# Mixer schedule: first output tile's C·B product and decay work moved into the end of the state scan, output stages reordered, and the masked C·B buffer moved

A Trainium2 kernel in raw Bass, reviewed for correctness before it was run.

## The reference

~~~python
import jax, jax.numpy as jnp
from jax import lax
import numpy as np
D_MODEL = 1024
BATCH = 1
SEQ = 512
DEPTH = 1
CTX_LEN = 256
GRID_W = 64
D_SSD = 1024
SSD_HEAD_DIM = 64
SSD_HEADS = D_SSD // SSD_HEAD_DIM
SSD_GROUPS = 4
SSD_HPG = SSD_HEADS // SSD_GROUPS
SSD_STATE = 128
SSD_CONV = 5
SSD_CHUNK = 128
D_CONV = 1024
SC_WIDTH = 3
D_MIX = D_SSD + D_CONV
XBC_DIM = D_SSD + 2 * SSD_GROUPS * SSD_STATE
IN_COLS = D_SSD + XBC_DIM + 2 * SSD_HEADS + 3 * D_CONV
PEER_HEADS = 8
PEER_N_KEYS = 128
PEER_N_EXPERTS = PEER_N_KEYS * PEER_N_KEYS
PEER_TOPK = 16
PEER_QUERY_DIM = 256
PEER_HALF = PEER_QUERY_DIM // 2
PEER_BLOCK = 128
N_MOD = 6
EPS = 1e-6
kernel_name = "hymba_ssd_shortconv_peer_prefix_block"
def rmsnorm(x, g):
    xf = x.astype(jnp.float32)
    y = xf * lax.rsqrt(jnp.mean(xf * xf, axis=-1, keepdims=True) + EPS)
    return y.astype(x.dtype) * g
def modulate(x, shift, scale):
    return x * (1 + scale) + shift
def dwconv_centred(u, w):
    K = w.shape[0]
    p = K // 2
    L = u.shape[-2]
    up = jnp.pad(u, [(0, 0)] * (u.ndim - 2) + [(p, p), (0, 0)])
    out = up[..., 0:L, :] * w[0]
    for k in range(1, K):
        out = out + up[..., k:k + L, :] * w[k]
    return out
def conv_rows(u, w):
    b, L, C = u.shape
    rows = L // GRID_W
    return dwconv_centred(u.reshape(b, rows, GRID_W, C), w).reshape(b, L, C)
def split_proj(proj):
    o = 0
    z = proj[..., o:o + D_SSD]; o += D_SSD
    xbc = proj[..., o:o + XBC_DIM]; o += XBC_DIM
    dt = proj[..., o:o + 2 * SSD_HEADS]; o += 2 * SSD_HEADS
    g_b = proj[..., o:o + D_CONV]; o += D_CONV
    g_c = proj[..., o:o + D_CONV]; o += D_CONV
    v = proj[..., o:o + D_CONV]
    return z, xbc, dt, g_b, g_c, v
def ssd_chunk_scan(xdt, a, bm, cm, h0):
    b, L, G, R, P = xdt.shape
    N = bm.shape[-1]
    Q = SSD_CHUNK
    nc = L // Q
    xdt = xdt.reshape(b, nc, Q, G, R, P)
    a = a.reshape(b, nc, Q, G, R)
    bm = bm.reshape(b, nc, Q, G, N)
    cm = cm.reshape(b, nc, Q, G, N)
    acs = jnp.cumsum(a, axis=2)
    lower = jnp.tril(jnp.ones((Q, Q), bool))[:, :, None, None]
    seg = acs[:, :, :, None] - acs[:, :, None, :]
    decay = jnp.exp(jnp.where(lower, seg, -jnp.inf))
    cb = jnp.einsum('bclgn,bcsgn->bclsg', cm, bm)
    y_diag = jnp.einsum('bclsg,bclsgr,bcsgrp->bclgrp', cb, decay, xdt)
    to_end = jnp.exp(acs[:, :, -1:] - acs)
    states = jnp.einsum('bclgn,bclgr,bclgrp->bcgrpn', bm, to_end, xdt)
    chunk_decay = jnp.exp(acs[:, :, -1])
    def step(h, inp):
        st, dec = inp
        return h * dec[..., None, None] + st, h
    h_final, h_enter = lax.scan(step, h0, (jnp.moveaxis(states, 1, 0), jnp.moveaxis(chunk_decay, 1, 0)))
    h_enter = jnp.moveaxis(h_enter, 0, 1)
    y_off = jnp.einsum('bclgn,bcgrpn,bclgr->bclgrp', cm, h_enter, jnp.exp(acs))
    return (y_diag + y_off).reshape(b, L, G, R, P), h_final
def ssd_prepare(xbc, dt_raw, conv_fn, conv_w, conv_b, dt_bias, a_log):
    xbc = jax.nn.silu(conv_fn(xbc, conv_w) + conv_b).astype(jnp.float32)
    b, L, _ = xbc.shape
    gn = SSD_GROUPS * SSD_STATE
    xs = xbc[..., :D_SSD].reshape(b, L, SSD_GROUPS, SSD_HPG, SSD_HEAD_DIM)
    bm = xbc[..., D_SSD:D_SSD + gn].reshape(b, L, SSD_GROUPS, SSD_STATE)
    cm = xbc[..., D_SSD + gn:].reshape(b, L, SSD_GROUPS, SSD_STATE)
    dt = jax.nn.softplus(dt_raw.astype(jnp.float32).reshape(b, L, 2, SSD_HEADS) + dt_bias.astype(jnp.float32))
    dt = dt.reshape(b, L, 2, SSD_GROUPS, SSD_HPG)
    a = dt * (-jnp.exp(a_log.astype(jnp.float32))).reshape(2, SSD_GROUPS, SSD_HPG)
    return xs, bm, cm, dt, a
def ssd_direction(xs, bm, cm, dt, a, h0, reverse):
    xdt = xs * dt[..., None]
    if reverse:
        xdt, a, bm, cm = jnp.flip(xdt, 1), jnp.flip(a, 1), jnp.flip(bm, 1), jnp.flip(cm, 1)
    y, h = ssd_chunk_scan(xdt, a, bm, cm, h0)
    if reverse:
        y = jnp.flip(y, 1)
    return y, h
def ssd_bidirectional(xs, bm, cm, dt, a, h0_fwd, h0_bwd):
    y_f, h_f = ssd_direction(xs, bm, cm, dt[:, :, 0], a[:, :, 0], h0_fwd, False)
    y_b, h_b = ssd_direction(xs, bm, cm, dt[:, :, 1], a[:, :, 1], h0_bwd, True)
    return y_f + y_b, h_f, h_b
def ssd_output(y, xs, z, d_skip, norm_g):
    b, L = y.shape[:2]
    y = y + d_skip.astype(jnp.float32).reshape(SSD_GROUPS, SSD_HPG)[..., None] * xs
    y = y.reshape(b, L, D_SSD) * jax.nn.silu(z.astype(jnp.float32))
    yg = y.reshape(b, L, SSD_GROUPS, D_SSD // SSD_GROUPS)
    yg = yg * lax.rsqrt(jnp.mean(yg * yg, axis=-1, keepdims=True) + EPS)
    return yg.reshape(b, L, D_SSD).astype(z.dtype) * norm_g
def shortconv_branch(g_b, g_c, v, conv_fn, w, norm_g):
    return rmsnorm(g_b * conv_fn(g_c * v, w), norm_g)
def token_mixer(h_lat, h_ctx, w_in, ssd_conv_w, ssd_conv_b, dt_bias, a_log, d_skip, ssd_norm_g,
                sc_conv_w, sc_norm_g, w_out, with_ctx_out):
    b = h_lat.shape[0]
    z_l, xbc_l, dt_l, gb_l, gc_l, v_l = split_proj(h_lat @ w_in)
    z_c, xbc_c, dt_c, gb_c, gc_c, v_c = split_proj(h_ctx @ w_in)
    xs_c, bm_c, cm_c, dtd_c, a_c = ssd_prepare(xbc_c, dt_c, dwconv_centred, ssd_conv_w, ssd_conv_b, dt_bias, a_log)
    h0 = jnp.zeros((b, SSD_GROUPS, SSD_HPG, SSD_HEAD_DIM, SSD_STATE), jnp.float32)
    y_c, hc_f, hc_b = ssd_bidirectional(xs_c, bm_c, cm_c, dtd_c, a_c, h0, h0)
    xs_l, bm_l, cm_l, dtd_l, a_l = ssd_prepare(xbc_l, dt_l, conv_rows, ssd_conv_w, ssd_conv_b, dt_bias, a_log)
    y_l, _, _ = ssd_bidirectional(xs_l, bm_l, cm_l, dtd_l, a_l, hc_f, hc_b)
    out_l = jnp.concatenate([ssd_output(y_l, xs_l, z_l, d_skip, ssd_norm_g),
                             shortconv_branch(gb_l, gc_l, v_l, conv_rows, sc_conv_w, sc_norm_g)], axis=-1) @ w_out
    out_c = None
    if with_ctx_out:
        out_c = jnp.concatenate([ssd_output(y_c, xs_c, z_c, d_skip, ssd_norm_g),
                                 shortconv_branch(gb_c, gc_c, v_c, dwconv_centred, sc_conv_w, sc_norm_g)], axis=-1) @ w_out
    return out_l, out_c
def peer(h, w_q, keys, u_tab, v_tab):
    b, L, D = h.shape
    tok = h.reshape(-1, PEER_BLOCK, D)
    def block(xb):
        T = xb.shape[0]
        q = (xb @ w_q).reshape(T, PEER_HEADS, 2, PEER_HALF)
        s = jnp.einsum('thpd,hpnd->thpn', q, keys).astype(jnp.float32)
        sv, si = lax.top_k(s, PEER_TOPK)
        cand = (sv[:, :, 0, :, None] + sv[:, :, 1, None, :]).reshape(T, PEER_HEADS, PEER_TOPK * PEER_TOPK)
        cv, ci = lax.top_k(cand, PEER_TOPK)
        i1 = jnp.take_along_axis(si[:, :, 0], ci // PEER_TOPK, axis=-1)
        i2 = jnp.take_along_axis(si[:, :, 1], ci % PEER_TOPK, axis=-1)
        eid = i1 * PEER_N_KEYS + i2
        g = jax.nn.softmax(cv, axis=-1).astype(xb.dtype)
        u = jnp.take(u_tab, eid, axis=0)
        act = jax.nn.gelu(jnp.einsum('thkd,td->thk', u, xb))
        return jnp.einsum('thk,thkd->td', g * act, jnp.take(v_tab, eid, axis=0))
    return lax.map(block, tok).reshape(b, L, D)
def setup_inputs(seed: int = 0) -> dict:
    key = jax.random.key(seed)
    ks = jax.random.split(key, 24)
    nrm = lambda k, shape, s: jax.random.normal(k, shape, jnp.float32) * s
    gain = lambda k, n: 1.0 + nrm(k, (DEPTH, n), 0.05)
    u = jax.random.uniform(ks[10], (DEPTH, 2, SSD_HEADS), jnp.float32)
    dt0 = jnp.exp(u * (np.log(0.1) - np.log(0.001)) + np.log(0.001)).astype(jnp.float32)
    dt_bias = dt0 + jnp.log(-jnp.expm1(-dt0))
    a_log = jnp.log(jax.random.uniform(ks[11], (DEPTH, 2, SSD_HEADS), jnp.float32, 1.0, 16.0))
    return {
        'x': nrm(ks[0], (BATCH, SEQ, D_MODEL), 1.0),
        'c': nrm(ks[1], (BATCH, D_MODEL), 1.0),
        'ctx': nrm(ks[2], (BATCH, CTX_LEN, D_MODEL), 1.0),
        'c_ctx': nrm(ks[3], (D_MODEL,), 1.0),
        'w_ada': nrm(ks[4], (DEPTH, D_MODEL, N_MOD * D_MODEL), 0.5 * D_MODEL ** -0.5),
        'b_ada': nrm(ks[5], (DEPTH, N_MOD * D_MODEL), 0.02),
        'g_pre_mix': gain(ks[6], D_MODEL),
        'g_post_mix': gain(ks[7], D_MODEL),
        'g_pre_ffn': gain(ks[8], D_MODEL),
        'g_post_ffn': gain(ks[9], D_MODEL),
        'w_in': nrm(ks[12], (DEPTH, D_MODEL, IN_COLS), D_MODEL ** -0.5),
        'ssd_conv_w': nrm(ks[13], (DEPTH, SSD_CONV, XBC_DIM), SSD_CONV ** -0.5),
        'ssd_conv_b': nrm(ks[14], (DEPTH, XBC_DIM), 0.02),
        'ssd_dt_bias': dt_bias,
        'ssd_a_log': a_log,
        'ssd_d': 1.0 + nrm(ks[15], (DEPTH, SSD_HEADS), 0.1),
        'ssd_norm_g': gain(ks[16], D_SSD),
        'sc_conv_w': nrm(ks[17], (DEPTH, SC_WIDTH, D_CONV), SC_WIDTH ** -0.5),
        'sc_norm_g': gain(ks[18], D_CONV),
        'w_out': nrm(ks[19], (DEPTH, D_MIX, D_MODEL), D_MIX ** -0.5),
        'peer_w_q': nrm(ks[20], (DEPTH, D_MODEL, PEER_HEADS * PEER_QUERY_DIM), D_MODEL ** -0.5),
        'peer_keys': nrm(ks[21], (DEPTH, PEER_HEADS, 2, PEER_N_KEYS, PEER_HALF), PEER_HALF ** -0.5),
        'peer_u': nrm(ks[22], (DEPTH, PEER_N_EXPERTS, D_MODEL), D_MODEL ** -0.5),
        'peer_v': nrm(ks[23], (DEPTH, PEER_N_EXPERTS, D_MODEL), D_MODEL ** -0.5),
    }
def reference(x, c, ctx, c_ctx, w_ada, b_ada, g_pre_mix, g_post_mix, g_pre_ffn, g_post_ffn,
              w_in, ssd_conv_w, ssd_conv_b, ssd_dt_bias, ssd_a_log, ssd_d, ssd_norm_g,
              sc_conv_w, sc_norm_g, w_out, peer_w_q, peer_keys, peer_u, peer_v):
    x_lat, x_ctx = x, ctx
    for layer in range(DEPTH):
        last = layer == DEPTH - 1
        mod_l = (jax.nn.silu(c) @ w_ada[layer] + b_ada[layer])[:, None, :]
        mod_c = jax.nn.silu(c_ctx) @ w_ada[layer] + b_ada[layer]
        sh1_l, sc1_l, gt1_l, sh2_l, sc2_l, gt2_l = jnp.split(mod_l, N_MOD, axis=-1)
        sh1_c, sc1_c, gt1_c, sh2_c, sc2_c, gt2_c = jnp.split(mod_c, N_MOD, axis=-1)
        h_l = modulate(rmsnorm(x_lat, g_pre_mix[layer]), sh1_l, sc1_l)
        h_c = modulate(rmsnorm(x_ctx, g_pre_mix[layer]), sh1_c, sc1_c)
        mix_l, mix_c = token_mixer(h_l, h_c, w_in[layer], ssd_conv_w[layer], ssd_conv_b[layer],
                                   ssd_dt_bias[layer], ssd_a_log[layer], ssd_d[layer], ssd_norm_g[layer],
                                   sc_conv_w[layer], sc_norm_g[layer], w_out[layer], not last)
        x_lat = x_lat + gt1_l * rmsnorm(mix_l, g_post_mix[layer])
        h2_l = modulate(rmsnorm(x_lat, g_pre_ffn[layer]), sh2_l, sc2_l)
        x_lat = x_lat + gt2_l * rmsnorm(peer(h2_l, peer_w_q[layer], peer_keys[layer], peer_u[layer], peer_v[layer]),
                                        g_post_ffn[layer])
        if not last:
            x_ctx = x_ctx + gt1_c * rmsnorm(mix_c, g_post_mix[layer])
            h2_c = modulate(rmsnorm(x_ctx, g_pre_ffn[layer]), sh2_c, sc2_c)
            x_ctx = x_ctx + gt2_c * rmsnorm(peer(h2_c, peer_w_q[layer], peer_keys[layer], peer_u[layer], peer_v[layer]),
                                            g_post_ffn[layer])
    return x_lat
_drawn_inputs = setup_inputs
def setup_inputs(seed=0):
    import zlib
    import numpy as np
    out = dict(_drawn_inputs(seed))
    spreads = {}
    factors = {'g_post_ffn': 3.797}
    for name, (base, spread) in spreads.items():
        noise = np.random.default_rng([zlib.crc32(name.encode()), seed]).standard_normal(out[name].shape)
        drawn = base * np.exp(spread * noise) if base else spread * noise
        out[name] = __import__('jax').numpy.asarray(drawn.astype(out[name].dtype))
    for name, factor in factors.items():
        out[name] = (out[name] * factor).astype(out[name].dtype)
    return out
~~~

## The kernel before

This version passed the check below.

Parts that the change does not touch are left out, as marked.

~~~python
from contextlib import ExitStack
import concourse.bass as bass
from concourse import mybir
F32 = mybir.dt.float32
U32 = mybir.dt.uint32
ALU = mybir.AluOpType
ACT = mybir.ActivationFunctionType
AX = mybir.AxisListType.X
P = 128
EPS = 1e-6
KB = 256
CONV_K, SC_K = 5, 3
TOP = 16
NBANK = 8
GRID = 64
TINY = -3.0e38
def build(nc, x, ctx_in, rows_a, rows_b, w_ada, w_in, w_dt, conv_w, dt_bias, a_log, d_skip, w_out, w_q, keys,
          uv_tab, out):
    SEQ, D = x.shape[1], x.shape[2]
    CTX = ctx_in.shape[1]
    KD = D // P
    LT, CT = SEQ // P, CTX // P
    NT = LT + CT
    HEADS = dt_bias.shape[2]
    XBC = conv_w.shape[2]
    NXB = XBC // P
    NX = D // P
    NG = (NXB - NX) // 2
    HPG = HEADS // NG
    HD = D // HEADS
    GW = HPG * HD
    NCTX = NX + NG
    NQ, NKEYS = keys.shape[1], keys.shape[2]
    PH = NQ // 2
    NE = PH * TOP
    WCOL = 256
    T_XBC = D // WCOL
    T_GB = T_XBC + XBC // WCOL
    T_GC, T_V = T_GB + D // WCOL, T_GB + 2 * D // WCOL
    WRING = 4
    NA = LT // 2
    HS = NA * P
    halves = (range(NA), range(NA, LT))
    SETUP = ["rowsA", ("ada1", 0), "rowsB", ("hT", 0), ("hT", 1), ("ada1", 1), ("ada1T", 0), ("hT", 2), ("hT", 3),
             ("ada1", 2), ("ada1T", 1), ("hT", 4), ("hT", 5), ("ada1", 3), ("ada1T", 2), ("ada1T", 3)]
    plan = []
    for step in SETUP:
        plan += [(*step, h) for h in range(2)] if step[0] == "hT" else [step]
    for ct in range(NXB):
        plan.append(("xl", ct))
        if ct < NCTX:
            plan.append(("xc", ct))
        if ct % 2 and ct > 1:
            plan.append(("ada2", ct // 2 - 1))
    plan += ["dtl", "dtc", ("ada2", NXB // 2 - 1), ("z", 0, 0), "dt"]
    plan += [("z", hq, 0) for hq in range(1, 4)]
    plan += [("xsT", m, h) for m in range(NT) for h in range(2)] + [("bT", m) for m in range(NT)]
    plan += ["acs", "m2T"]
    fwd = [("f", m) for m in range(LT, NT)] + [("f", m) for m in range(LT - 1)]
    bwd = [("b", m) for m in reversed(range(LT, NT))] + [("b", m) for m in reversed(range(1, LT))]
    steps = [s for pair in zip(fwd, bwd) for s in pair]
    projs = [(kind, ct) for ct in range(NX) for kind in ("gc", "v", "gb")]
    NXST = 3
    SCHED = [("x", k) for k in range(NXST)]
    n_proj = 0
    def add_proj():
        nonlocal n_proj
        if n_proj < len(projs):
            SCHED.append(("proj", n_proj))
            n_proj += 1
    for k in range(len(steps)):
        if k % 2 == 0:
            add_proj()
        SCHED.append(("step", k))
        if k + NXST < len(steps):
            SCHED.append(("x", k + NXST))
    for m in range(LT):
        SCHED += [("cb", m), ("r", (m, 0))]
        for g in range(NG):
            SCHED.append(("m", (m, g)))
            if m and g == 0:
                SCHED += [("out", (m - 1, 0)), ("out", (m - 1, 1))]
            if m == LT - 1 and g == 1:
                SCHED.append(("gn", 0))
            add_proj()
            if g == 2:
                SCHED.append(("diag", (m, 0)))
            if g + 1 < NG:
                SCHED.append(("r", (m, g + 1)))
            SCHED.append(("y", (m, g)))
        if m == LT - 1:
            SCHED.append(("yT", 0))
        SCHED += [("off", m), ("diag", (m, 1))]
        add_proj()
    SCHED += [("out", (LT - 1, 0)), ("out", (LT - 1, 1))]
    while n_proj < len(projs):
        add_proj()
    for kind, n in SCHED:
        if kind == "proj":
            plan.append((*projs[n], 0))
        elif kind == "step":
            plan += [("st", n, 0), ("st", n, 1)]
        elif kind == "cb":
            plan.append(("cb", n))
        elif kind == "r":
            plan.append(("r", *n))
        elif kind == "y" and n[1] % 2 == 0:
            plan.append(("y", n[0], n[1] // 2))
        elif kind == "yT":
            plan += [("yT", n, h) for h in range(2)]
        elif kind == "off":
            plan += [(nm, n, h) for nm in ("of", "ob") for h in range(2)]
    plan += [("wa", 0, 0, 1), ("wa", 0, 0, 0), ("ss", 0), ("wa", 0, 1, 1), ("wa", 0, 1, 0)]
    plan += [("yT", 1, h) for h in range(2)] + [("wa", 1, 0, 1)]
    place = {name: (n % NBANK, n // NBANK) for n, name in enumerate(plan)}
    assert len(place) == len(plan)
    NPK = LT * NE
    NBT = NPK // 2
    BT = NE // 2
    BP = TOP
    QB = NQ // 4
    units = [(2 * tp + i, 2 * qh + k) for tp in range(2) for qh in range(QB // 2) for i in range(2) for k in range(2)]
    assert len(set(units)) == LT * QB
    NUA = len(units) // 2
    groups = [(0, 0, (0,)), (0, 0, (1,))]
    groups += [(n // QB, n % QB, (0, 1)) for n in range(1, LT * QB)]
    def unit_steps(u):
        return [("q", *u, 0), ("q", *u, 1), ("qT", *u), ("s", *u)]
    pe_side, act_side, dve_side = ([[] for _ in range(NBT)] for _ in range(3))
    ready = {}
    def query_unit(u, p, gap=2):
        ready[u] = p + 2 * gap + 3
        for item, n in zip(unit_steps(u), (p, p + 1, p + 1 + gap, p + 1 + 2 * gap)):
            pe_side[n].append(item)
            act_side[n + 1].append(item)
    dve_side[1].append(("wad", 1, 1))
    act_side[2].append(("n1", 1))
    for n in range(2):
        dve_side[3 + n].append(("n2", 1, n))
        dve_side[6 + n].append(("n4", 1, n))
    act_side[5].append(("n3", 1))
    pe_side[8].append(("h2T", 1))
    act_side[9].append(("h2T", 1))
    for u, p, gap in zip(units[1:NUA], (0, 9, 11, 13, 17, 20, 23), (1, 1, 1, 1, 2, 2, 2)):
        query_unit(u, p, gap)
    def late_pair(s):
        return 25 + s + s // 3
    def product(s, item):
        pe_side[late_pair(s)].append(item)
        act_side[late_pair(s) + 1].append(item)
    for hq in range(4):
        product(2 * hq, ("z", hq, 0))
        product(2 * hq + 1, ("z", hq, 1))
        dve_side[late_pair(2 * hq + 1) + 2].append(("zy", hq))
    p = late_pair(7) + 3
    act_side[p].append(("gs", NA))
    act_side[p + 1].append(("gs", NA + 1))
    act_side[p + 2].append(("gr",))
    dve_side[p + 3].append(("gn", NA))
    dve_side[p + 4].append(("gn", NA + 1))
    for n, (kind, ct) in enumerate(projs):
        product(8 + n, ("proj", n))
        p = late_pair(8 + n)
        if kind == "v":
            dve_side[p + 1].append(("conv", ct))
        elif kind == "gb":
            dve_side[p + 1].append(("gate", ct))
            act_side[p + 2].append(("sq", ct))
            dve_side[p + 3].append(("sqa", ct))
    s = 8 + len(projs)
    for m in halves[1]:
        product(s, ("yT", m))
        dve_side[late_pair(s) + 1].append(("yT", m))
        s += 1
    for i in range(16):
        product(s + i, ("wo", i // 4, i // 2 % 2, i % 2))
        if i == 1:
            p = late_pair(s + i)
            pe_side[p].append(("ss",))
            dve_side[p + 1].append(("ss",))
            act_side[p + 2].append(("sr",))
            dve_side[p + 3].append(("sx",))
        if i % 4 == 3:
            dve_side[late_pair(s + i) + 2].append(("mix", i // 4))
    p = late_pair(s + 15) + 3
    act_side[p].append(("n1", NA))
    act_side[p].append(("n1", NA + 1))
    both_pairs = set()
    for i, (kind, m) in enumerate((kind, m) for kind in ("n2", "n4") for m in halves[1]):
        for n in range(2):
            at_pair = p + 1 + 2 * i + n + (kind == "n4")
            dve_side[at_pair].append((kind, m, n))
            both_pairs.add(at_pair)
    act_side[p + 2].append(("n3", NA))
    act_side[p + 4].append(("n3", NA + 1))
    p += 10
    for i, m in enumerate(halves[1]):
        pe_side[p + i].append(("h2T", m))
        act_side[p + i + 1].append(("h2T", m))
    p += 2
    for n, u in enumerate(units[NUA:]):
        query_unit(u, p + 6 * n)
    def by_pe(n):
        return n % 2 == 1 or n // 2 in both_pairs
    pe_rows, dve_rows = [0], [0]
    for n in range(NPK):
        pe_rows.append(pe_rows[-1] + by_pe(n))
        dve_rows.append(dve_rows[-1] + (not by_pe(n)))
    def rows_in_turn(first, side):
        seq = list(first)
        for j in range(NBT):
            if j and j % BT == 0:
                seq.append(("vs", j // BT - 1))
            seq.append(("pk", j))
            seq += side[j]
            g = j // BP + 2
            if g < len(groups):
                if j % BP == 11:
                    seq.append(("rank", g))
                if j % BP == 12:
                    seq.append(("norm", g))
            if j >= BT and j % BT in (0, 1, 3, 4):
                seq.append(("fin", j // BT - 1, (0, 1, 3, 4).index(j % BT)))
        return seq + [("vs", LT - 1)] + [("fin", LT - 1, n) for n in range(4)]
    RANK_PIECES = 40
    rank_at = [(None, 0)] * NBT
    for g in range(2, len(groups)):
        end = (g - 2) * BP + 12
        begin = max(0, end - BP, ready.get(groups[g][0:2], 0))
        for j in range(begin, end):
            done = RANK_PIECES * (j - begin) // (end - begin)
            rank_at[j] = (g, RANK_PIECES * (j + 1 - begin) // (end - begin) - done)
    first_unit = [("h2T", 0)] + [(kind, i) for i in range(2) for kind in ("q0", "qT0", "s0")]
    PE_SEQ = rows_in_turn(first_unit + [("wa", 1, 0, 0, i) for i in range(2)] + [("wa", 1, 1, part, i) for part in (1, 0) for i in range(2)],
                          pe_side)
    ACT_SEQ = rows_in_turn(first_unit + [("rank", 0), ("wad", 1, 1), ("rank", 1)], act_side)
    DVE_SEQ = rows_in_turn([("rank", 0), ("norm", 0), ("wad", 1, 0), ("rank", 1), ("norm", 1)], dve_side)
    used = [sum(b == i for b, _ in place.values()) for i in range(NBANK)]
    for name, b in ((("wa", 1, 0, 0), 6), (("wa", 1, 1, 1), 7), (("wa", 1, 1, 0), 6)):
        place[name] = (b, used[b])
        used[b] += 1
    qring = []
    for step in PE_SEQ:
        if step[0] == "h2T":
            qring += [("h2T", step[1], h) for h in range(2)]
        elif step[0] == "q" and step[3] == 0:
            qring.append(step[:3])
        elif step[0] in ("qT", "s", "q0", "qT0", "s0"):
            qring.append(step)
        elif step[0] == "z" and step[2] == 0:
            qring.append(("z", step[1], 1))
        elif step[0] == "proj":
            qring.append((*projs[step[1]], 1))
        elif step[0] == "yT":
            qring += [("yT", step[1], h) for h in range(2)]
        elif step[0] == "ss":
            qring.append(("ss", 1))
        elif step[0] == "wo" and step[3] == 0:
            qring.append((*step[:3], 1))
    for n, name in enumerate(qring):
        place[name] = (n % 4, used[n % 4] + n // 4)
    for t in range(LT):
        for h in range(2):
            b = 4 + 2 * (t % 2) + h
            place["vs", t, h] = (b, used[b] + t // 2)
    with ExitStack() as stack:
        def sb(name, shape, dt=F32):
            return stack.enter_context(nc.sbuf_tensor(name, shape, dt))
        def sem(name):
            return stack.enter_context(nc.semaphore(name))
        arena = sb("arena", [P, 196 * KB])
        def at(kib, *dims):
            n = 1
            for d in dims:
                n *= d
            lo = int(kib * KB)
            v = arena[:, lo:lo + n]
            if len(dims) == 1:
                return v
            names = "abcd"[:len(dims)]
            return v.rearrange(f"p ({' '.join(names)}) -> p {' '.join(names)}", **dict(zip(names, dims)))
        wring = at(0, WRING, KD, WCOL)
        hTl, hTc = at(32, 2, KD, HS), at(48, KD, CTX)
        xbl = at(56, NXB, SEQ)
        xbc_c = at(88, NCTX, CTX)
        zs = at(104, NA, D)
        yB = at(136, NA, D)
        scT = [at(112, NX, HS), at(120, NX, HS)]
        xin = at(164, NT, D)
        junk = at(56, NT, D)
        Bt = at(120, NT, NG * P)
        xs = at(164, NT, D)
        hf = at(56, LT, D)
        hb = at(144, LT, D)
        gcs, gcv, cv = [[at(k + n, 2, HS) for k in (88, 144)] for n in (0, 2, 4)]
        sq, sqacc = [[at(k + n, HS) for k in (88, 144)] for n in (6, 7)]
        atri = [at(k, HPG * P) for k in (100, 102, 188, 190)]
        mrow1 = at(140, 2 * D)
        dtT = at(100, NT * P)
        rdiag = at(148, NT, P)
        wada = at(104, 2, KD, WCOL)
        asum = at(152, 2, 2 * WCOL)
        xst = [at(k, D) for k in (188, 192, 96)]
        after, before = at(132, P), at(132.5, P)
        decay = at(48, 2, HPG * P)
        mdec = at(52, 2, HPG * P)
        mback = at(96, 2, HPG * P)
        yT_A, yT_B = [at(164, NX, P), at(160, NX, P)], at(40, NX, HS)
        wod = [at(k, KD, WCOL) for k in (56, 64, 72, 80)]
        mod2r = at(134, P)
        x1 = [at(k, NA, D) for k in (32, 144)]
        mixes = [at(144, NA, D), yB]
        h2s = [at(128, NA, D), at(40, NA, D)]
        mix, h2 = ([v[m // NA][:, m % NA] for m in range(LT)] for v in (mixes, h2s))
        x1t = [x1[m // NA][:, m % NA] for m in range(LT)]
        sBt = at(176, 2, 512)
        ROW_GT1, ROW_GT2, ROW_SC2, ROW_SH2 = range(4)
        rows = [at(k, D) for k in (180, 184, 188, 192)]
        all_rows = at(180, 4 * D)
        row_scratch = nc.dram_tensor("row_scratch", (4 * KD, P), F32).ap()
        wqs = [wring[:, n] for n in range(WRING)]
        kTt = at(48, NQ, P)
        h2T = at(120, NA, KD, P)
        scur = at(104, NUA, 4, NKEYS)
        qt, qTt = at(152, 2, 512), at(156, 2, 4, P)
        gslot = [at(k, 2 * D) for k in (88, 96, 56, 64, 72, 80)]
        NGS = len(gslot)
        vbuf, vacc = at(160, D), at(164, D)
        onehot = at(168, 4, TOP, TOP)
        NDG = 4
        ident, ones = sb("ident", [P, P]), sb("ones", [P, P])
        early = sb("early", [P, 4, P])
        upper, lower, colA, colB = (early[:, n] for n in range(4))
        rowA, rowB = at(132, P), at(133, P)
        A_CW, A_CB, A_NG, A_SG, A_C = 0, 80, 96, 104, 112
        B_SW, B_GPM, B_GQM, B_GPF, B_GQF, B_BA = 0, 24, 32, 40, 48, 56
        nB = 104
        cs = sb("cs", [P, 2, KD])
        mod1 = sb("mod1", [P, 2 * KD, 2])
        mod2 = sb("mod2", [P, 4 * KD])
        ssum, rstd = sb("ssum", [P, NT]), sb("rstd", [P, NT])
        wdt = sb("wdt", [P, KD, 2 * HEADS])
        dtb, alog, drow = sb("dtb", [P, 2 * HEADS]), sb("alog", [P, 2 * HEADS]), sb("drow", [P, HEADS])
        SM = [P, 2, NT, HEADS]
        NSM = 2 * NT * HEADS
        smalls = sb("smalls", [P, 6 * NSM])
        adec, acs, dts, eacs, edec, wst = (
            smalls[:, n * NSM:(n + 1) * NSM].rearrange("p (d m h) -> p d m h", d=2, m=NT) for n in range(6))
        dtx, dta, dte, dtu, dtl, tot = (at(132 + n, 2, NT, HEADS) for n in range(6))
        gss, grs = sb("gss", [P, LT * NG]), sb("grs", [P, LT * NG])
        scss, mss, mrs = sb("scss", [P, LT]), sb("mss", [P, LT]), sb("mrs", [P, LT])
        xss, xrs = sb("xss", [P, LT]), sb("xrs", [P, LT])
        epsc, modr = sb("epsc", [P, 1]), sb("modr", [P, 4 * KD])
        yoff = at(120, D)
        yacc = [at(160, D)] * NA + [yB[:, m] for m in range(NA)]
        cbm = at(124, 2, NG, P)
        iota_j, iota_i = sb("iota_j", [P, TOP]), sb("iota_i", [P, TOP], mybir.dt.int32)
        def small(half_kib, *dims, dt=F32):
            v = at(half_kib / 2, *dims)
            return v if dt == F32 else v.bitcast(dt)
        eid = [small(344 + n, PH * TOP, dt=U32) for n in range(2)]
        gate = [small(346 + n, PH * TOP) for n in range(2)]
        dots, gelu, wexp = small(348, PH * TOP), small(349, PH * TOP), small(350, PH * TOP)
        sv, si = at(175.5, 4, TOP), at(175.75, 4, TOP).bitcast(U32)
        diag = smalls[:, 0:NDG * P].rearrange("p (n t) -> p n t", n=NDG)
        cand = [early[:, 0:2].rearrange("p a b -> p (a b)"), smalls[:, NDG * P + 14 * TOP:NDG * P + 30 * TOP]]
        part = lambda n, m: smalls[:, NDG * P + n * TOP:NDG * P + (n + m) * TOP].rearrange("p (l k) -> p l k", k=TOP)
        cva, cia, gaten = part(0, 2), part(2, 2).bitcast(U32), part(4, 2)
        kab, e12 = part(6, 4).bitcast(U32), part(10, 4)
        gsum, ginv = sb("gsum", [P, 2]), sb("ginv", [P, 2])
        fss, frs = sb("fss", [P, 1]), sb("frs", [P, 1])
        bank = [stack.enter_context(nc.psum_tensor(f"bank{i}", [P, 512], F32)) for i in range(NBANK)]
        full = [sem(f"bank{i}_full") for i in range(NBANK)]
        free = [sem(f"bank{i}_free") for i in range(NBANK)]
        s_rowsb = sem("late_vector_rows_loaded")
        s_rows, s_vec, s_x = sem("vector_rows_loaded"), sem("row_vectors_loaded"), [sem(f"tokens{m}_loaded") for m in range(NT)]
        s_w = [sem(f"weights{i}_loaded") for i in range(WRING)]
        s_wused = sem("ada_weights_used")
        s_atri = sem("log_decays_masked")
        s_wdt, s_x1, s_keys = sem("dt_weights_loaded"), sem("tokens_reloaded"), sem("keys_loaded")
        s_cst2, s_const, s_dti = sem("constants_filled"), sem("constants_built"), sem("eps_set")
        s_wada, s_ak, s_asum = [sem(f"modulation_weights{i}_loaded") for i in range(2)], sem("product_added"), sem("products_summed")
        s_cs, s_mod1 = sem("silu_c_ready"), sem("mod1_ready")
        s_ss, s_sqrt, s_rstd, s_rdiag = sem("squares_summed"), sem("x_root_ready"), sem("x_inverse_root"), sem("x_diagonal")
        s_hmod = [sem("tokens_modulated_by_act"), sem("tokens_modulated_by_dve")]
        s_xb = sem("xbc_ready")
        s_dtx, s_dte, s_dtl = sem("dt_biased"), sem("dt_exp"), sem("dt_log")
        s_a, s_acs, s_edec = sem("decay_ready"), sem("acs_ready"), sem("decays_exp")
        s_xst, s_tri = sem("xst_ready"), sem("strict_triangles")
        s_sq, s_sqa = sem("sc_squared"), sem("sc_squares_added")
        s_m, s_mu, s_y = sem("mdec_ready"), sem("mdec_used"), sem("y_ready")
        s_gss, s_groot, s_yn = sem("group_squares"), sem("group_root"), sem("y_normed")
        s_scr, s_scn, s_mod2 = sem("sc_root"), sem("sc_normed"), sem("mod2_ready")
        s_mss, s_mr, s_x1n = sem("mix_squares"), sem("mix_root"), sem("x1_ready")
        s_xss, s_xr, s_h2 = sem("x1_squares"), sem("x1_root"), sem("h2_ready")
        s_scur, s_cv, s_ge = sem("scores_staged"), sem("candidates_ranked"), sem("gate_exp")
        s_gready, s_eid = sem("gates_ready"), sem("expert_ids_ready")
        s_gsl = [sem(f"row{i}_landed") for i in range(NGS)]
        s_dot, s_gelu, s_wexp = sem("dot_done"), sem("gelu_ready"), sem("weights_ready")
        s_diag, s_peused, s_vadd = sem("diagonal_ready"), sem("row_multiplied"), sem("row_added")
        s_vcp = sem("products_copied")
        s_fss, s_froot, s_fin, s_out = sem("out_squares"), sem("out_root"), sem("out_ready"), sem("out_stored")
        s_zy, s_sqB, s_sqaB = sem("late_z_multiplied"), sem("late_sc_squared"), sem("late_sc_squares_added")
        s_scB, s_x1B = sem("late_sc_scaled"), sem("late_tokens_reloaded")
        s_dve = sem("dve_step")
        s_rowst, s_rowb, s_scA = sem("modulation_rows_stored"), sem("modulation_rows_spread"), sem("sc_scaled")
        s_wod, s_wou = [sem(f"output_weights{i}_loaded") for i in range(4)], sem("output_weights_used")
        def hT_tile(m, k):
            if m < LT:
                return hTl[:, m // NA, k, m % NA * P:(m % NA + 1) * P]
            return hTc[:, k, (m - LT) * P:(m - LT + 1) * P]
        def yT_tile(m, k):
            return yT_A[m][:, k] if m < NA else yT_B[:, k, (m - NA) * P:(m - NA + 1) * P]
        def unit_name(kind, u):
            return (kind, *units[u]) if u else (kind + "0", 1)
        def hT_tiles(m, h):
            if m < LT:
                return hTl[:, m // NA, 4 * h:4 * h + 4, m % NA * P:(m % NA + 1) * P]
            return hTc[:, 4 * h:4 * h + 4, (m - LT) * P:(m - LT + 1) * P]
        def bank_of(name):
            return bank[place[name][0]]
        def claim(name):
            b, n = place[name]
            if n:
                nc.tensor.wait_ge(free[b], n)
            return bank[b]
        def filled(ins, name):
            ins.then_inc(full[place[name][0]], 1)
        def release(ins, name):
            ins.then_inc(free[place[name][0]], 1)
        def await_read(eng, name):
            b, n = place[name]
            eng.wait_ge(free[b], n + 1)
        def await_filled(eng, name):
            b, n = place[name]
            eng.wait_ge(full[b], n + 1)
        def await_bank(eng, name):
            await_filled(eng, name)
            return bank_of(name)
        def landed(eng, n):
            eng.wait_ge(s_gsl[n % NGS], 16 * (n // NGS + 1))
        def row_u(n):
            return gslot[n % NGS][:, 0:D]
        def row_v(n):
            return gslot[n % NGS][:, D:2 * D]
        loads, users = [], []
        def add_load(w, j, user):
            loads.append((w, j))
            users.append(user)
        N_ADA1, N_ADA2 = 2 * D // WCOL, 4 * D // WCOL
        for n in range(N_ADA1):
            add_load(w_ada, n, ("ada1", n // 2) if n % 2 else n // 2 + 1)
        xbc_0 = len(loads)
        for n in range(XBC // WCOL):
            ct = 2 * n + 1
            add_load(w_in, T_XBC + n, ("xc" if ct < NCTX else "xl", ct))
        z_0, proj_load, wo_0, wq_0 = [0, 0], {}, [0, 0], [0, 0]
        def mixer_loads(half):
            z_0[half] = len(loads)
            for n in range(D // WCOL):
                add_load(w_in, n, ("z", n, half))
            for kind, n in projs:
                if n % 2 == 0:
                    proj_load[kind, n, half] = proj_load[kind, n + 1, half] = len(loads)
                    add_load(w_in, {"gc": T_GC, "v": T_V, "gb": T_GB}[kind] + n // 2, (kind, n + 1, half))
            wo_0[half] = len(loads)
            if half == 0:
                for part in (1, 0):
                    for i in range(2):
                        add_load(w_out, part * (D // WCOL) + i, ("wa", 1, 0, part))
                return
            for n in range(D // WCOL):
                for part in range(2):
                    add_load(w_out, part * (D // WCOL) + n, ("wo", n, part, half))
        def query_loads(half):
            wq_0[half] = len(loads)
            for n in range(2 * QB):
                last = [u for u in units if u[1] == n // 2 and u[0] in halves[half]][-1]
                add_load(w_q, n, ("q", *last))
        mixer_loads(0)
        query_loads(0)
        mixer_loads(1)
        query_loads(1)
        block = stack.enter_context(nc.Block())
        @block.sync
        def _(sp):
            sp.dma_start(rowA, rows_a).then_inc(s_rows, 16)
            for n, (w, j) in enumerate(loads):
                if n == wq_0[0]:
                    await_filled(sp, ("ob", LT - 1, 1))
                    for part in (1, 0):
                        for i in range(2):
                            slot = 2 * (1 - part) + i
                            sp.dma_start(wod[slot].rearrange("p k n -> p (k n)"),
                                         w_out[part * (D // WCOL) + 2 + i]).then_inc(s_wod[slot], 16)
                if n == wq_0[1]:
                    await_filled(sp, ("ss", 1))
                    sp.dma_start(x1[1], x[0, HS:SEQ].rearrange("(m p) d -> p m d", p=P)).then_inc(s_x1B, 16)
                for m in {2: (0, 1), 3: (2, 3), 4: (4, 5)}.get(n, ()):
                    src = x[0, m * P:(m + 1) * P] if m < LT else ctx_in[0, (m - LT) * P:(m - LT + 1) * P]
                    sp.dma_start(xin[:, m], src).then_inc(s_x[m], 16)
                if n >= WRING:
                    user = users[n - WRING]
                    if isinstance(user, int):
                        sp.wait_ge(s_wused, user)
                    else:
                        await_filled(sp, user)
                sp.dma_start(wring[:, n % WRING].rearrange("p k n -> p (k n)"), w[j]).then_inc(s_w[n % WRING], 16)
            for t in range(LT):
                sp.wait_ge(s_fin, t + 1)
                sp.dma_start(out[0, t * P:(t + 1) * P, :], x1t[t]).then_inc(s_out, 16)
            sp.wait_ge(s_out, 16 * LT)
        @block.gpsimd
        def _(pool):
            nc.gpsimd.memset(ident[:], 0.0).then_inc(s_cst2, 1)
            nc.gpsimd.memset(upper[:], 1.0).then_inc(s_cst2, 1)
# ... lines 517 to 565 left out
            waiting, n_r = [], 0
            for kind, n in SCHED:
                if kind == "r":
                    m, g = n
                    b = m * NG + g
                    if b == 1:
                        await_filled(pool, ("st", len(steps) - 1, 1))
                    if b == 0:
                        pool.wait_ge(s_xst, 1)
# ... lines 575 to 618 left out
        def _(pe):
# ... lines 620 to 662 left out
            def project_T(name, w, j, hT):
                ps = claim(name)
                src = hT(0)
                dst = ps[:, :].rearrange("p (h n) -> p h n", h=2) if len(src.shape) == 3 else ps[:, 0:src.shape[1]]
                for k in range(KD):
                    if name in (("xl", 0), ("xc", 0)):
# ... lines 669 to 733 left out
            NSC = NT * HEADS
# ... lines 735 to 744 left out
            def step(k):
                d, m = steps[k]
                pe.wait_ge(s_xst, k + 1)
                for h in range(2):
# ... lines 749 to 754 left out
            def c_times_b(m):
                ps = claim(("cb", m))
                for g in range(NG):
                    last = mm(ps[:, g * P:(g + 1) * P], xbl[:, NX + g, m * P:(m + 1) * P],
                              xbl[:, NX + NG + g, m * P:(m + 1) * P], start=True, stop=True)
                filled(last, ("cb", m))
            def decay_sums(mg):
                m, g = mg
# ... lines 763 to 785 left out
            def entering(m):
                await_read(pe, ("st", len(steps) - 1, 1))
                for nm, hs in (("of", hf), ("ob", hb)):
                    for h in range(2):
# ... lines 790 to 795 left out
            def y_transpose(m):
                pe.wait_ge(s_yn, m + 1)
                src = zs[:, m] if m < NA else yB[:, m - NA]
                for h in range(2):
# ... lines 800 to 802 left out
                    filled(last, ("yT", m, h))
            parts = {"proj": proj, "step": step, "cb": c_times_b, "r": decay_sums, "y": diagonal, "off": entering,
                     "yT": y_transpose}
            for kind, n in SCHED:
                if kind in parts:
                    parts[kind](n)
# ... lines 809 to 957 left out
        def _(act):
            A = nc.scalar.activation
# ... lines 960 to 1058 left out
            def sc_scale(ct):
                act.wait_ge(s_sqa, ct + 1)
                A(scT[0][:, ct], scT[0][:, ct], ACT.Copy, scale=colA[:, A_SG + ct:A_SG + ct + 1]).then_inc(s_scA, 1)
            for kind, n in SCHED:
                if kind == "proj" and projs[n][0] == "gc":
                    ct = projs[n][1]
# ... lines 1065 to 1151 left out
            def scores(m, q4):
                ps = await_bank(act, ("s", m, q4))
                u = units.index((m, q4))
                if u >= NUA:
                    act.wait_ge(s_cv, max(g for g in range(len(groups)) if groups[g][0:2] == units[u - NUA]) + 1)
                release(A(scur[:, u % NUA].rearrange("p i n -> p (i n)"), ps[:, :], ACT.Copy), ("s", m, q4))
                await_read(act, ("s", m, q4))
# ... lines 1159 to 1170 left out
            def gates(g):
                nh = len(groups[g][2])
                act.wait_ge(s_cv, g + 1)
                A(gaten[:, 0:nh], gaten[:, 0:nh], ACT.Exp).then_inc(s_ge, 1)
# ... lines 1175 to 1232 left out
        def _(dve):
            V = nc.vector
# ... lines 1235 to 1296 left out
            for ct in range(NXB):
# ... lines 1298 to 1307 left out
                for k in (0, 1, 3, 4):
                    for i, (name, d, s) in enumerate(views):
                        settle(len(views) - 1 - (i if k == 4 else 0))
                        w = colA[:, A_CW + k * NXB + ct:A_CW + k * NXB + ct + 1]
                        if k == 4:
# ... lines 1313 to 1352 left out
            NSC = NT * HEADS
# ... lines 1354 to 1366 left out
            def scaled_x(k):
                d, m = steps[k]
                if k >= NXST:
                    await_filled(dve, ("st", k - NXST, 1))
                V.tensor_tensor(heads(xst[k % NXST]), heads(xs[:, m]), per_head(wst[:, int(d == "b"), m, :]),
                                ALU.mult).then_inc(s_xst, 1)
            def step(k):
                d, m = steps[k]
                di = int(d == "b")
                hs = hf if d == "f" else hb
                order = [s[1] for s in steps if s[0] == d]
                i = order.index(m)
                slots = [1, 0, 1, 2, 3] if d == "f" else [2, 3, 2, 1, 0]
# ... lines 1380 to 1411 left out
            def c_times_b(m):
                cb = await_bank(dve, ("cb", m)).rearrange("p (g l) -> p g l", g=NG)
                tri_g = lambda tri: tri[:].unsqueeze(1).to_broadcast([P, NG, P])
                post(V.tensor_tensor(cbm[:, 0], cb, tri_g(upper), ALU.mult))
                read_link(V.tensor_tensor(cbm[:, 1], cb, tri_g(lower), ALU.mult), ("cb", m))
            def dt_times_cb(mg):
                m, g = mg
# ... lines 1419 to 1427 left out
                for d in range(2):
                    post(V.tensor_tensor(dst[d], cbm[:, d, g].unsqueeze(1).to_broadcast([P, HPG, P]),
                                         dts[:, d, m, hs].unsqueeze(2).to_broadcast([P, HPG, P]), ALU.mult))
                settle()
# ... lines 1432 to 1445 left out
            def output(md):
                m, di = md
                nm = ("of", "ob")[di]
                for h in range(2):
# ... lines 1450 to 1454 left out
                    link(V.tensor_tensor(yacc[m][:, cols], yacc[m][:, cols], yoff[:, cols], ALU.add))
                if di == 0 or m >= NA:
                    return
                V.tensor_tensor(zs[:, m], zs[:, m], yacc[m], ALU.mult).then_inc(s_y, 1)
# ... lines 1459 to 1481 left out
            await_read(dve, ("z", 3, 0))
            parts = {"proj": proj, "x": scaled_x, "step": step, "cb": c_times_b,
                     "r": dt_times_cb, "m": decay_matrix, "diag": diagonal_part, "out": output,
                     "gn": lambda n: [group_scale(m) for m in halves[0]], "yT": y_drain}
            for kind, n in SCHED:
                if kind in parts:
                    parts[kind](n)
# ... lines 1489 to 1540 left out
            def top16(vals, out_v, out_i):
                n = range(len(vals))
                step = {}
                for i in n:
# ... lines 1545 to 1564 left out
            def rank(g):
                t, q4, hs = groups[g]
                nh = len(hs)
                dve.wait_ge(s_scur, units.index((t, q4)) + 2 if g else 1)
                lists = [2 * i + side for i in range(nh) for side in range(2)]
# ... lines 1570 to 1610 left out
            def gate_norm(g):
                t, q4, hs = groups[g]
                nh = len(hs)
                lo = (2 * q4 + hs[0]) * TOP
                dve.wait_ge(s_ge, g + 1)
# ... lines 1616 to 1684 left out
_INS = ["x", "ctx", "rows_a", "rows_b", "w_ada", "w_in", "w_dt", "ssd_conv_w", "ssd_dt_bias", "ssd_a_log", "ssd_d",
# ... lines 1686 to 1704 left out
def kernel(**inputs):
# ... lines 1706 to 1711 left out
    for name in _INS:
        a = np.ascontiguousarray(inputs[name])
        arrays[f"in_{name}"] = a
        args.append(nc.dram_tensor(f"in_{name}", a.shape, mybir.dt.from_np(a.dtype), kind="ExternalInput").ap())
    out = nc.dram_tensor("out", inputs["x"].shape, F32, kind="ExternalOutput").ap()
# ... lines 1717 to 1720 left out
~~~

## The change

The change hides the start of the output phase behind the last two state-scan steps. The C·B product and first decay block of tile 0 are issued before step 8, and their decay matrix is formed between steps 8 and 9. The forward half of each tile's entering-state output is also drained right after that tile's `off`, instead of after the next tile's first decay matrix. The masked product `cbm` moves from 124 KiB to 128 KiB so that it no longer covers the B tiles the last scan steps still read.

~~~diff
--- before.py
+++ after.py
@@ -70,17 +70,23 @@
             n_proj += 1
     for k in range(len(steps)):
         if k % 2 == 0:
             add_proj()
+        if k == len(steps) - 2:
+            SCHED += [("cb", 0), ("r", (0, 0))]
         SCHED.append(("step", k))
+        if k == len(steps) - 2:
+            SCHED.append(("m", (0, 0)))
         if k + NXST < len(steps):
             SCHED.append(("x", k + NXST))
     for m in range(LT):
-        SCHED += [("cb", m), ("r", (m, 0))]
+        if m:
+            SCHED += [("cb", m), ("r", (m, 0))]
         for g in range(NG):
-            SCHED.append(("m", (m, g)))
+            if m or g:
+                SCHED.append(("m", (m, g)))
             if m and g == 0:
-                SCHED += [("out", (m - 1, 0)), ("out", (m - 1, 1))]
+                SCHED.append(("out", (m - 1, 1)))
             if m == LT - 1 and g == 1:
                 SCHED.append(("gn", 0))
             add_proj()
             if g == 2:
@@ -91,9 +97,10 @@
         if m == LT - 1:
             SCHED.append(("yT", 0))
         SCHED += [("off", m), ("diag", (m, 1))]
         add_proj()
-    SCHED += [("out", (LT - 1, 0)), ("out", (LT - 1, 1))]
+        SCHED.append(("out", (m, 0)))
+    SCHED.append(("out", (LT - 1, 1)))
     while n_proj < len(projs):
         add_proj()
     for kind, n in SCHED:
         if kind == "proj":
@@ -352,9 +359,9 @@
         xss, xrs = sb("xss", [P, LT]), sb("xrs", [P, LT])
         epsc, modr = sb("epsc", [P, 1]), sb("modr", [P, 4 * KD])
         yoff = at(120, D)
         yacc = [at(160, D)] * NA + [yB[:, m] for m in range(NA)]
-        cbm = at(124, 2, NG, P)
+        cbm = at(128, 2, NG, P)
         iota_j, iota_i = sb("iota_j", [P, TOP]), sb("iota_i", [P, TOP], mybir.dt.int32)
         def small(half_kib, *dims, dt=F32):
             v = at(half_kib / 2, *dims)
             return v if dt == F32 else v.bitcast(dt)
~~~

## The check

The check is the build for the chip, then a run in the instruction-level simulator with its race detector on. The run must end, and the outputs must be finite and agree with the reference within bounds. The ways it can end:

A. it passes
B. a data race: two accesses to the same memory (SBUF, PSUM or DRAM) that nothing orders, a PSUM bank conflict among them
C. a semaphore race: a wait that different increments can meet, or an increment or clear that is not ordered with a wait and can change what the wait sees
D. deadlock or hang: instructions wait on each other for ever, whether the build finds the cycle, the simulator stops, or the run times out
E. NaN or inf turns up in an output or on the way
F. wrong values: finite, but they differ from the reference by more than the check allows
G. a read of memory that was never written or still holds another tile's data, or an access out of bounds
H. the build refuses the kernel: no space, an operand or instruction that the hardware rules do not allow, or a check of the builder such as low-precision accumulation
I. the chip stops the program with an error

## The review, before the run

**Step numbering.** With LT=4 and NT=6, `steps` is f4, b5, f5, b4, f0, b3, f1, b2, f2, b1. `len(steps) - 2` is 8, so the new order is: proj, cb(0), r(0,0), step 8 (f2), m(0,0), step 9 (b1). Scaled tokens come from `xst[k % NXST]` with NXST=3, so step 8 reads `xst[2]` and step 9 reads `xst[0]`. `("x", 8)` is scheduled after step 5, so `xst[2]` holds live data until the PE finishes step 8.

**`cbm` against `Bt`.** `Bt` is 120..132 KiB at 2 KiB per tile. The new `cbm` at 128..132 covers Bt[4] and Bt[5], which only steps 0 to 3 read. The DVE writes `cbm` after `await_bank(dve, ("cb", m))`, and the PE fills that bank after step 7. Steps 8 and 9 read Bt[2] (124..126) and Bt[1] (122..124). The old address would have collided with Bt[2]. Safe.

**`mback` against `xst[2]` (least trust).** `mback = at(96, 2, HPG * P)` is 1024 floats, 96..100 KiB. `xst = [at(k, D) for k in (188, 192, 96)]` puts `xst[2]` on exactly the same bytes.

`dt_times_cb` writes two destinations, `dst[d]` for d in 0 and 1. The name and the shape indicate mdec for forward and mback for backward; the lines that define `dst` are not shown. Before the change, r(0,0) came after the DVE's step 9, whose read of the state bank proved that the PE had finished with every `xst`. Now r(0,0) precedes step 8 on both engines.

The DVE enters it once cb(0) is filled and `cbm` is written. The PE meanwhile runs r(0,0) and then step 8, which waits only for `s_xst >= 9` and for old banks to be freed. None of these waits orders the PE's read of `xst[2]` before the DVE's write of `mback`. The architecture page of the Trainium skill says that engines run in parallel and only semaphores order them. If the write lands first, step 8 would also accumulate wrong data into `hf`.

Two things could rescue it: a state wait inside the hidden part of `dt_times_cb`, or `mback` being written first in `decay_matrix`, which stays after step 8. The old order made such a wait needless, so its presence is unlikely.

**`atri`.** Block 0 presumably uses 100..104, clear of all `xst`. The other pair at 188..192 covers `xst[0]`, and the pool guards it with `await_filled(pool, ("st", len(steps) - 1, 1))` at b == 1. Safe.

**`xbl` and `hf`.** `hf` covers 56..72. `c_times_b` reads B and C rows at 72..88. Safe.

**`decay` and `mdec`.** They use 48..56, over `hTc`, whose projections ended long before. Safe.

**PSUM ring.** `plan` is built from SCHED, so claims follow PE order. st8 half 0 reuses the bank of the projection before step 6, and st9 half 1 reuses the bank of st7 half 0. y(0,0) reuses that of cb(0), and the next projection that of r(0,0). Each is released by work that does not depend on the new claimant, so no cycle appears.

**Projection order.** Five projections still precede r(0,0), so the relative order of projections and decay blocks is unchanged for ACT and Pool.

**Early `out(m, 0)`.** `off` precedes it in PE order, and `entering` waits for the last state to be read before filling its banks. `yoff` (120..124) therefore does not meet live Bt[0] or Bt[1]. `yacc` for tiles 0 and 1 is shared, but out(0,1) still comes before diag(1,0). The diag-then-out adjacency already existed for the last tile. Safe.

**Counts, shapes, numerics.** Each cb, r, m and out item still appears once per tile or block, and `len(place) == len(plan)` holds. The arithmetic is unchanged.

Chances: A 0.19, B 0.69, C 0.01, D 0.03, E 0.01, F 0.05, G 0.01, H 0.01, I 0.00.

Forecast: B

## The result

The version failed with a data race.

~~~text
RaceCondition: Single-core race (core 0)
WRITE(arena) without proper synchronization with prior op READ(arena) which is PE instruction #627, but this WRITE is only synchronized with PE instructions through #624.
Prior Instruction I-3427 :  PE Matmult wait:S[bank4_free]>=13 out=[dt.float32@bank4_set:[[512, 128], [1, 256]]] in=[dt.float32@arena_set+24576:[[50176, 128], [1, 256]], dt.float32@arena_set+31744:[[50176, 128], [1, 128]]] start_tensor_calc=True stop_tensor_calc=True tile_size=(128, 128) tile_position=(0, 0) 
Current Instruction I-9741 : DVE TensorTensor out=[dt.float32@arena_set+24576:[[50176, 128], [1, 512]]] in=[dt.float32@arena_set+33280:[[50176, 128], [0, 4], [1, 128]], dt.float32@smalls_set+480:[[1152, 128], [1, 4], [0, 128]]] op=AluOpType.mult  update:S[dve_step]++1
~~~

## The repair

A later version passed the same check. Against the failing version:

~~~diff
--- before.py
+++ after.py
@@ -66,22 +66,22 @@
     def add_proj():
         nonlocal n_proj
         if n_proj < len(projs):
             SCHED.append(("proj", n_proj))
             n_proj += 1
     for k in range(len(steps)):
         if k % 2 == 0:
             add_proj()
         if k == len(steps) - 2:
-            SCHED += [("cb", 0), ("r", (0, 0))]
+            SCHED.append(("cb", 0))
         SCHED.append(("step", k))
         if k == len(steps) - 2:
-            SCHED.append(("m", (0, 0)))
+            SCHED += [("r", (0, 0)), ("m", (0, 0))]
         if k + NXST < len(steps):
             SCHED.append(("x", k + NXST))
     for m in range(LT):
         if m:
             SCHED += [("cb", m), ("r", (m, 0))]
         for g in range(NG):
             if m or g:
                 SCHED.append(("m", (m, g)))
             if m and g == 0:
~~~

## Why

The fault is the placement `SCHED += [("cb", 0), ("r", (0, 0))]` just before `SCHED.append(("step", k))` at `k == len(steps) - 2`. PE, ACT, DVE and Pool each walk `SCHED`, and on the DVE `"r"` is `dt_times_cb`.

**The write.** The tool's write starts at arena float 24576. With KB = 256 floats per KiB that is 96 KiB, the start of `mback = at(96, 2, HPG * P)`. Its first input, 33280, is 130 KiB, which is `cbm[:, 1, 0]`: the buffer starts at 128 KiB and one direction takes 512 floats. Its second input is `smalls` 480. NSM is 2·6·16 = 192, so `dts` starts at 384, and direction 1 adds 96. This is therefore d = 1, m = 0, g = 0 of `post(V.tensor_tensor(dst[d], cbm[:, d, g]...`, which also fits `op=AluOpType.mult` and `S[dve_step]++1`.

**The read.** The PE reads 256 columns from the same 96 KiB, and 128 columns from 31744, which is 124 KiB. The second is tile 2 of `Bt = at(120, NT, NG * P)`, group 0. The first is `xst[2]`, from `xst = [at(k, D) for k in (188, 192, 96)]`, group 0.

`steps[8]` is f2, and 8 % 3 is 2. The bank confirms it. The first projection of `SCHED` is entry 85 of `plan`, and counting on puts cb(0) at 106, r(0,0) at 107 and step 8 half 0 at 108. Entry 108 is bank 4, round 13, which is the message's `wait:S[bank4_free]>=13`.

**The order.** The DVE enters r(0,0) once cb(0) has been filled and `cbm` written. cb(0) comes before step 8 on the PE, so its completion says nothing about step 8. The tool puts it as synchronised "only ... through #624" against a read at #627.

The PE's wait in step 8, `pe.wait_ge(s_xst, k + 1)`, orders the PE after the DVE filled `xst[2]`. It does not order this later DVE write after the PE's read. In the version before, the DVE reached r(0,0) only after its own step 9, so this write followed the scan in DVE program order.

**The repair.** It leaves `("cb", 0)` before step 8 and moves `("r", (0, 0))` after it: `SCHED += [("r", (0, 0)), ("m", (0, 0))]`. Both edited places are one move.

The DVE now passes its own step 8 before it writes `mback`. That step consumes the state products, so it should follow the PE's reads of `xst[2]`; its waits are in omitted lines, and the passing run supports this. Nothing refills `xst[2]` later, because the last load, k = 9, uses `xst[0]`. The dependence is real, so this is a cure and does not merely silence the check.

The new address of `cbm` and the reordered `out` entries play no part in the race, and the repair keeps both. The `cbm` move is needed for the early cb(0): at 124 KiB it would have covered `Bt[2]`, which step 8 reads.

**Not settled.** The body that picks `dst` and the DVE's wait inside step 8 are not printed. The tool reports one race only. The write spans 512 floats, so it also covers group 1 of `xst[2]`. Which PE instruction is #624 is not printed; the last matmul of cb(0) would fit.

## On a chip

Harmful if the DVE's write lands first: step 8 then multiplies masked C·B products scaled by dt in place of scaled tokens, and the forward state is silently wrong. This rests on the code and on the Trainium skill's "Trainium Architecture — The Big Picture", which says that engines run in parallel, that only semaphores order them, and that unsynchronised access to the same memory is a real hazard. Which side would win on a chip is not shown.

## The review in hindsight

The review forecast B and named the racing pair. The deciding step was to lay the moved work against the buffer map: "`mback = at(96, 2, HPG * P)` is 1024 floats, 96..100 KiB" against `xst[2]` at 96. It then asked what orders the two once r(0,0) precedes step 8, and found that none of the known waits orders the PE's read before the DVE's write.

It left open two rescues in omitted lines, a hidden state wait in `dt_times_cb` and a first write in `decay_matrix`. The tool's instruction closes both: the write is the `cbm` by `dts` product of `dt_times_cb`, and it is unordered with step 8.

One detail the report adds: the whole of `mback` matches `xst[2]`, as the review said, and the reported write of block 0 covers the first 512 floats, 96..98 KiB. That is groups 0 and 1 of step 8, which is enough for the race.

## What to carry to other kernels

When a stage is moved earlier in a shared schedule, list every buffer it writes and find which other names cover the same bytes in the arena. For each, check that the last reader still comes earlier and that a wait proves it. The old position may have given that order through an earlier wait in the writer's own program order, with no semaphore written for this pair. Moving only the part whose outputs are free, here the C·B product, can keep some of the overlap.
